# Memory-attention softmax in the second block: negated queries, a fused add-and-minimum on VectorE that also moves the scores to SBUF, and the matching waits on TensorE

A Trainium2 kernel in raw Bass, reviewed for correctness before it was run.

## The reference

~~~python
import math
import jax, jax.numpy as jnp
from jax import lax
import numpy as np
D_MODEL = 1024
BATCH = 1
SEQ = 512
DEPTH = 2
POOL_WIDTH = D_MODEL // 4
FOURIER_WIDTH = D_MODEL // 4
ATTN_WIDTH = D_MODEL // 2
POOL_WINDOWS = (2, 4, 8, 16)
N_POOL_GROUPS = len(POOL_WINDOWS)
POOL_GROUP_DIM = POOL_WIDTH // N_POOL_GROUPS
N_FOURIER_GROUPS = 4
FOURIER_GROUP_DIM = FOURIER_WIDTH // N_FOURIER_GROUPS
ATTN_HEADS = 4
ATTN_HEAD_DIM = ATTN_WIDTH // (2 * ATTN_HEADS)
ATTN_V_DIM = 2 * ATTN_HEAD_DIM
Q_BLOCK = 128
D_FF = 2816
IN_COLS = POOL_WIDTH + FOURIER_WIDTH + 3 * ATTN_WIDTH
NORM_EPS = 1e-6
def alibi_slopes(n_heads):
    return jnp.array([2.0 ** (-8.0 * (i + 1) / n_heads) for i in range(n_heads)], dtype=jnp.float32)
def lambda_init_fn(layer_idx):
    return 0.8 - 0.6 * math.exp(-0.3 * layer_idx)
def rmsnorm(x, g):
    xf = x.astype(jnp.float32)
    y = xf * lax.rsqrt(jnp.mean(xf * xf, axis=-1, keepdims=True) + NORM_EPS)
    return (y * g.astype(jnp.float32)).astype(x.dtype)
def swiglu(x, w_gate, w_up, w_down):
    return (jax.nn.silu(x @ w_gate) * (x @ w_up)) @ w_down
def pool_mixer(a, pool_w, pool_scale):
    B, S, _ = a.shape
    af = a.reshape(B, S, N_POOL_GROUPS, POOL_GROUP_DIM).astype(jnp.float32)
    prefix = jnp.concatenate(
        [jnp.zeros((B, 1, N_POOL_GROUPS, POOL_GROUP_DIM), jnp.float32), jnp.cumsum(af, axis=1)], axis=1)
    t = jnp.arange(S)
    outs = []
    for g, w in enumerate(POOL_WINDOWS):
        left = w // 2
        right = w - 1 - left
        hi = jnp.minimum(t + right + 1, S)
        lo = jnp.maximum(t - left, 0)
        pg = prefix[:, :, g]
        win_sum = jnp.take(pg, hi, axis=1) - jnp.take(pg, lo, axis=1)
        cnt = (hi - lo).astype(jnp.float32)[None, :, None]
        outs.append(win_sum / cnt - af[:, :, g])
    m = jnp.stack(outs, axis=2).astype(a.dtype)
    y = jnp.einsum('bsgc,gcd->bsgd', m, pool_w).reshape(B, S, POOL_WIDTH)
    return y * pool_scale
def fourier_mixer(f, fourier_w):
    B, S, _ = f.shape
    f4 = f.reshape(B, S, N_FOURIER_GROUPS, FOURIER_GROUP_DIM).astype(jnp.float32)
    y = jnp.real(jnp.fft.fft2(f4, axes=(1, 3), norm='ortho'))
    y = y.astype(f.dtype).reshape(B, S, FOURIER_WIDTH)
    return y @ fourier_w
def diff_attention(q, k, v, lam, lam_init, head_norm):
    B, S = q.shape[0], q.shape[1]
    n_blk = S // Q_BLOCK
    scale = ATTN_HEAD_DIM ** -0.5
    slopes = alibi_slopes(ATTN_HEADS)
    kpos = jnp.arange(S, dtype=jnp.float32)
    qb = q.reshape(B, n_blk, Q_BLOCK, ATTN_HEADS, 2, ATTN_HEAD_DIM).transpose(1, 0, 2, 3, 4, 5)
    def one_block(args):
        q_blk, i = args
        qpos = (i * Q_BLOCK + jnp.arange(Q_BLOCK)).astype(jnp.float32)
        bias = -slopes[:, None, None] * jnp.abs(qpos[:, None] - kpos[None, :])
        s = jnp.einsum('bqhjd,bkhjd->bhjqk', q_blk, k).astype(jnp.float32) * scale + bias[None, :, None]
        p = jax.nn.softmax(s, axis=-1)
        attn = p[:, :, 0] - lam.astype(jnp.float32) * p[:, :, 1]
        return jnp.einsum('bhqk,bkhe->bqhe', attn.astype(v.dtype), v)
    o = lax.map(one_block, (qb, jnp.arange(n_blk)))
    o = o.transpose(1, 0, 2, 3, 4).reshape(B, S, ATTN_HEADS, ATTN_V_DIM)
    o = rmsnorm(o, head_norm.reshape(ATTN_HEADS, ATTN_V_DIM)) * (1.0 - lam_init)
    return o.reshape(B, S, ATTN_WIDTH)
def first_inputs(seed: int = 0) -> dict:
    key = jax.random.key(seed)
    ks = jax.random.split(key, 24)
    f32 = jnp.float32
    def nrm(k, shape, fan_in):
        return jax.random.normal(k, shape, f32) * (fan_in ** -0.5)
    def gain(k, shape):
        return 1.0 + 0.05 * jax.random.normal(k, shape, f32)
    return {
        "x": jax.random.normal(ks[0], (BATCH, SEQ, D_MODEL), f32),
        "ffn1_norm": gain(ks[1], (DEPTH, D_MODEL)),
        "ffn1_w_gate": nrm(ks[2], (DEPTH, D_MODEL, D_FF), D_MODEL),
        "ffn1_w_up": nrm(ks[3], (DEPTH, D_MODEL, D_FF), D_MODEL),
        "ffn1_w_down": nrm(ks[4], (DEPTH, D_FF, D_MODEL), D_FF),
        "mix_norm": gain(ks[5], (DEPTH, D_MODEL)),
        "w_in": nrm(ks[6], (DEPTH, D_MODEL, IN_COLS), D_MODEL),
        "pool_w": nrm(ks[7], (DEPTH, N_POOL_GROUPS, POOL_GROUP_DIM, POOL_GROUP_DIM), POOL_GROUP_DIM),
        "pool_scale": gain(ks[8], (DEPTH, POOL_WIDTH)),
        "fourier_w": nrm(ks[9], (DEPTH, FOURIER_WIDTH, FOURIER_WIDTH), FOURIER_WIDTH),
        "lam_q1": 0.1 * jax.random.normal(ks[10], (DEPTH, ATTN_HEAD_DIM), f32),
        "lam_k1": 0.1 * jax.random.normal(ks[11], (DEPTH, ATTN_HEAD_DIM), f32),
        "lam_q2": 0.1 * jax.random.normal(ks[12], (DEPTH, ATTN_HEAD_DIM), f32),
        "lam_k2": 0.1 * jax.random.normal(ks[13], (DEPTH, ATTN_HEAD_DIM), f32),
        "attn_head_norm": gain(ks[14], (DEPTH, ATTN_WIDTH)),
        "w_out": nrm(ks[15], (DEPTH, D_MODEL, D_MODEL), D_MODEL),
        "ffn2_norm": gain(ks[16], (DEPTH, D_MODEL)),
        "ffn2_w_gate": nrm(ks[17], (DEPTH, D_MODEL, D_FF), D_MODEL),
        "ffn2_w_up": nrm(ks[18], (DEPTH, D_MODEL, D_FF), D_MODEL),
        "ffn2_w_down": nrm(ks[19], (DEPTH, D_FF, D_MODEL), D_FF),
        "final_norm": gain(ks[20], (D_MODEL,)),
    }
def first_block(x, ffn1_norm, ffn1_w_gate, ffn1_w_up, ffn1_w_down, mix_norm, w_in, pool_w, pool_scale,
              fourier_w, lam_q1, lam_k1, lam_q2, lam_k2, attn_head_norm, w_out,
              ffn2_norm, ffn2_w_gate, ffn2_w_up, ffn2_w_down, final_norm):
    B, S, _ = x.shape
    c0 = POOL_WIDTH
    c1 = c0 + FOURIER_WIDTH
    c2 = c1 + ATTN_WIDTH
    c3 = c2 + ATTN_WIDTH
    for l in range(DEPTH):
        h = rmsnorm(x, ffn1_norm[l])
        x = x + 0.5 * swiglu(h, ffn1_w_gate[l], ffn1_w_up[l], ffn1_w_down[l])
        h = rmsnorm(x, mix_norm[l])
        p = h @ w_in[l]
        a = p[..., :c0]
        f = p[..., c0:c1]
        q = p[..., c1:c2].reshape(B, S, ATTN_HEADS, 2, ATTN_HEAD_DIM)
        k = p[..., c2:c3].reshape(B, S, ATTN_HEADS, 2, ATTN_HEAD_DIM)
        v = p[..., c3:].reshape(B, S, ATTN_HEADS, ATTN_V_DIM)
        lam_init = lambda_init_fn(l)
        lam = (jnp.exp(jnp.sum(lam_q1[l].astype(jnp.float32) * lam_k1[l].astype(jnp.float32)))
               - jnp.exp(jnp.sum(lam_q2[l].astype(jnp.float32) * lam_k2[l].astype(jnp.float32)))
               + lam_init)
        y_pool = pool_mixer(a, pool_w[l], pool_scale[l])
        y_four = fourier_mixer(f, fourier_w[l])
        y_attn = diff_attention(q, k, v, lam, lam_init, attn_head_norm[l]).astype(x.dtype)
        y = jnp.concatenate([y_pool, y_four, y_attn], axis=-1) @ w_out[l]
        x = x + y
        h = rmsnorm(x, ffn2_norm[l])
        x = x + 0.5 * swiglu(h, ffn2_w_gate[l], ffn2_w_up[l], ffn2_w_down[l])
    return rmsnorm(x, final_norm)
HEAD_DIM = 64
N_HEADS_MOBA = 6
N_HEADS_DIL = 6
N_HEADS_MEM = 4
D_MOBA = N_HEADS_MOBA * HEAD_DIM
D_DIL = N_HEADS_DIL * HEAD_DIM
D_MEM = N_HEADS_MEM * HEAD_DIM
D_MIX = D_MOBA + D_DIL + D_MEM
D_IN = 4 * D_MOBA + 4 * D_DIL + 2 * D_MEM
N_MEM = 256
MOBA_BLOCK = 256
MOBA_TOPK = 3
MOBA_Q_CHUNK = 32
DIL_PATTERNS = ((128, 1), (512, 4), (2048, 16))
ROPE_THETA = 10000.0
EPS = 1e-6
def rms_norm(x, g):
    xf = x.astype(jnp.float32)
    y = xf * lax.rsqrt(jnp.mean(xf * xf, axis=-1, keepdims=True) + EPS)
    return (y * g.astype(jnp.float32)).astype(x.dtype)
def rope(x):
    T = x.shape[2]
    half = HEAD_DIM // 2
    inv = ROPE_THETA ** (-jnp.arange(half, dtype=jnp.float32) / half)
    ang = jnp.arange(T, dtype=jnp.float32)[:, None] * inv[None, :]
    cos, sin = jnp.cos(ang), jnp.sin(ang)
    x1 = x[..., :half].astype(jnp.float32)
    x2 = x[..., half:].astype(jnp.float32)
    out = jnp.concatenate([x1 * cos - x2 * sin, x2 * cos + x1 * sin], axis=-1)
    return out.astype(x.dtype)
def to_heads(t, n):
    B, T, _ = t.shape
    return t.reshape(B, T, n, HEAD_DIM).transpose(0, 2, 1, 3)
def from_heads(t):
    B, H, T, dh = t.shape
    return t.transpose(0, 2, 1, 3).reshape(B, T, H * dh)
def moba_attention(q, k, v):
    B, H, T, dh = q.shape
    nb = -(-T // MOBA_BLOCK)
    Tp = nb * MOBA_BLOCK
    pad = ((0, 0), (0, 0), (0, Tp - T), (0, 0))
    q, k, v = jnp.pad(q, pad), jnp.pad(k, pad), jnp.pad(v, pad)
    kb = k.reshape(B, H, nb, MOBA_BLOCK, dh)
    vb = v.reshape(B, H, nb, MOBA_BLOCK, dh)
    k_mean = jnp.mean(kb.astype(jnp.float32), axis=3)
    topk = min(MOBA_TOPK, nb - 1)
    n_chunks = Tp // MOBA_Q_CHUNK
    q_chunks = q.reshape(B, H, n_chunks, MOBA_Q_CHUNK, dh).transpose(2, 0, 1, 3, 4)
    b_ix = jnp.arange(B)[:, None, None, None]
    h_ix = jnp.arange(H)[None, :, None, None]
    scale = dh ** -0.5
    def one_chunk(args):
        ci, qc = args
        start = ci * MOBA_Q_CHUNK
        c = start // MOBA_BLOCK
        q_pos = start + jnp.arange(MOBA_Q_CHUNK)
        k_pos = c * MOBA_BLOCK + jnp.arange(MOBA_BLOCK)
        own_k = lax.dynamic_index_in_dim(kb, c, axis=2, keepdims=False)
        own_v = lax.dynamic_index_in_dim(vb, c, axis=2, keepdims=False)
        s_own = jnp.einsum('bhqd,bhkd->bhqk', qc, own_k).astype(jnp.float32) * scale
        s_own = jnp.where(k_pos[None, :] <= q_pos[:, None], s_own, -jnp.inf)
        if topk == 0:
            p = jax.nn.softmax(s_own, axis=-1).astype(vb.dtype)
            return jnp.einsum('bhqk,bhkd->bhqd', p, own_v)
        gate = jnp.einsum('bhqd,bhnd->bhqn', qc.astype(jnp.float32), k_mean)
        gate = jnp.where(jnp.arange(nb) < c, gate, -jnp.inf)
        _, idx = lax.top_k(gate, topk)
        valid = idx < c
        sel_k = kb[b_ix, h_ix, idx]
        sel_v = vb[b_ix, h_ix, idx]
        s_sel = jnp.einsum('bhqd,bhqnkd->bhqnk', qc, sel_k).astype(jnp.float32) * scale
        s_sel = jnp.where(valid[..., None], s_sel, -jnp.inf)
        s_sel = s_sel.reshape(B, H, MOBA_Q_CHUNK, topk * MOBA_BLOCK)
        p = jax.nn.softmax(jnp.concatenate([s_own, s_sel], axis=-1), axis=-1).astype(vb.dtype)
        p_own = p[..., :MOBA_BLOCK]
        p_sel = p[..., MOBA_BLOCK:].reshape(B, H, MOBA_Q_CHUNK, topk, MOBA_BLOCK)
        return (jnp.einsum('bhqk,bhkd->bhqd', p_own, own_v)
                + jnp.einsum('bhqnk,bhqnkd->bhqd', p_sel, sel_v))
    out = lax.map(one_chunk, (jnp.arange(n_chunks, dtype=jnp.int32), q_chunks))
    return out.transpose(1, 2, 0, 3, 4).reshape(B, H, Tp, dh)[:, :, :T]
def dilated_attention(q, k, v):
    B, H, T, dh = q.shape
    scale = dh ** -0.5
    outs, lses = [], []
    for window, dil in DIL_PATTERNS:
        W = window // dil
        n = -(-T // (W * dil))
        L = n * W * dil
        pad = ((0, 0), (0, 0), (0, L - T), (0, 0))
        def split(t):
            return jnp.pad(t, pad).reshape(B, H, n, W, dil, dh).transpose(0, 1, 4, 2, 3, 5)
        qs, ks, vs = split(q), split(k), split(v)
        prev = ((0, 0), (0, 0), (0, 0), (1, 0), (0, 0), (0, 0))
        k_cat = jnp.concatenate([jnp.pad(ks, prev)[:, :, :, :-1], ks], axis=4)
        v_cat = jnp.concatenate([jnp.pad(vs, prev)[:, :, :, :-1], vs], axis=4)
        s = jnp.einsum('bhrnqd,bhrnkd->bhrnqk', qs, k_cat).astype(jnp.float32) * scale
        i = jnp.arange(W)[:, None]
        j = jnp.arange(2 * W)[None, :]
        band = (j >= i) & (j <= i + W)
        first = (jnp.arange(n)[:, None, None] > 0) | (j[None] >= W)
        s = jnp.where(band[None] & first, s, -jnp.inf)
        lse = jax.nn.logsumexp(s, axis=-1)
        p = jnp.exp(s - lse[..., None]).astype(v.dtype)
        o = jnp.einsum('bhrnqk,bhrnkd->bhrnqd', p, v_cat)
        outs.append(o.transpose(0, 1, 3, 4, 2, 5).reshape(B, H, L, dh)[:, :, :T])
        lses.append(lse.transpose(0, 1, 3, 4, 2).reshape(B, H, L)[:, :, :T])
    w = jax.nn.softmax(jnp.stack(lses, axis=0), axis=0)
    o_all = jnp.stack(outs, axis=0).astype(jnp.float32)
    return jnp.einsum('pbht,pbhtd->bhtd', w, o_all).astype(q.dtype)
def memory_attention(q, k, v):
    s = jnp.einsum('bhqd,bhkd->bhqk', q, k).astype(jnp.float32) * (HEAD_DIM ** -0.5)
    p = jax.nn.softmax(s, axis=-1).astype(v.dtype)
    return jnp.einsum('bhqk,bhkd->bhqd', p, v)
def hybrid_layer(x, mem, norm_g, w_in, w_out, mem_norm_g, w_mem_kv, qk_g):
    h = rms_norm(x, norm_g)
    proj = jnp.einsum('btd,de->bte', h, w_in)
    sizes = [D_MOBA] * 4 + [D_DIL] * 4 + [D_MEM] * 2
    cuts = [int(c) for c in np.cumsum(sizes)[:-1]]
    a_q, a_k, a_v, a_g, b_q, b_k, b_v, b_g, m_q, m_g = jnp.split(proj, cuts, axis=-1)
    qa = rope(rms_norm(to_heads(a_q, N_HEADS_MOBA), qk_g[0]))
    ka = rope(rms_norm(to_heads(a_k, N_HEADS_MOBA), qk_g[1]))
    oa = from_heads(moba_attention(qa, ka, to_heads(a_v, N_HEADS_MOBA)))
    qb = rope(rms_norm(to_heads(b_q, N_HEADS_DIL), qk_g[2]))
    kb = rope(rms_norm(to_heads(b_k, N_HEADS_DIL), qk_g[3]))
    ob = from_heads(dilated_attention(qb, kb, to_heads(b_v, N_HEADS_DIL)))
    mkv = jnp.einsum('bmd,de->bme', rms_norm(mem, mem_norm_g), w_mem_kv)
    m_k, m_v = jnp.split(mkv, 2, axis=-1)
    qm = rms_norm(to_heads(m_q, N_HEADS_MEM), qk_g[4])
    km = rms_norm(to_heads(m_k, N_HEADS_MEM), qk_g[5])
    om = from_heads(memory_attention(qm, km, to_heads(m_v, N_HEADS_MEM)))
    y = jnp.concatenate([oa * jax.nn.silu(a_g), ob * jax.nn.silu(b_g), om * jax.nn.silu(m_g)], axis=-1)
    return x + jnp.einsum('bte,ed->btd', y, w_out)
def second_inputs(seed: int = 0) -> dict:
    key = jax.random.key(seed)
    ks = jax.random.split(key, 10)
    f32 = jnp.float32
    x = jax.random.normal(ks[0], (BATCH, SEQ, D_MODEL), f32)
    mem = jax.random.normal(ks[1], (BATCH, N_MEM, D_MODEL), f32)
    norm_g = 1.0 + 0.02 * jax.random.normal(ks[2], (DEPTH, D_MODEL), f32)
    w_in = jax.random.normal(ks[3], (DEPTH, D_MODEL, D_IN), f32) * D_MODEL ** -0.5
    w_out = jax.random.normal(ks[4], (DEPTH, D_MIX, D_MODEL), f32) * (D_MIX ** -0.5) / math.sqrt(2 * DEPTH)
    mem_norm_g = 1.0 + 0.02 * jax.random.normal(ks[5], (DEPTH, D_MODEL), f32)
    w_mem_kv = jax.random.normal(ks[6], (DEPTH, D_MODEL, 2 * D_MEM), f32) * D_MODEL ** -0.5
    qk_g = 1.0 + 0.02 * jax.random.normal(ks[7], (DEPTH, 6, HEAD_DIM), f32)
    return {"x": x, "mem": mem, "norm_g": norm_g, "w_in": w_in, "w_out": w_out,
            "mem_norm_g": mem_norm_g, "w_mem_kv": w_mem_kv, "qk_g": qk_g}
def second_block(x, mem, norm_g, w_in, w_out, mem_norm_g, w_mem_kv, qk_g):
    for layer in range(DEPTH):
        x = hybrid_layer(x, mem, norm_g[layer], w_in[layer], w_out[layer],
                         mem_norm_g[layer], w_mem_kv[layer], qk_g[layer])
    return x
def setup_inputs(seed=0):
    out = dict(first_inputs(seed))
    for name, value in second_inputs(seed + 1).items():
        if name != "x":
            out[name + "_2"] = value
    return out
def reference(
    x, ffn1_norm, ffn1_w_gate, ffn1_w_up, ffn1_w_down, mix_norm, w_in, pool_w, pool_scale,
    fourier_w, lam_q1, lam_k1, lam_q2, lam_k2, attn_head_norm, w_out, ffn2_norm, ffn2_w_gate,
    ffn2_w_up, ffn2_w_down, final_norm, mem_2, norm_g_2, w_in_2, w_out_2, mem_norm_g_2,
    w_mem_kv_2, qk_g_2,
):
    x = first_block(
        x, ffn1_norm, ffn1_w_gate, ffn1_w_up, ffn1_w_down, mix_norm, w_in, pool_w, pool_scale,
        fourier_w, lam_q1, lam_k1, lam_q2, lam_k2, attn_head_norm, w_out, ffn2_norm,
        ffn2_w_gate, ffn2_w_up, ffn2_w_down, final_norm,
    )
    return second_block(
        x, mem_2, norm_g_2, w_in_2, w_out_2, mem_norm_g_2, w_mem_kv_2, qk_g_2,
    )
_drawn_inputs = setup_inputs
def setup_inputs(seed=0):
    import zlib
    import numpy as np
    out = dict(_drawn_inputs(seed))
    spreads = {}
    factors = {'mem_2': 2.718, 'norm_g_2': 8.0, 'mem_norm_g_2': 8.0, 'qk_g_2': 8.0}
    for name, (base, spread) in spreads.items():
        noise = np.random.default_rng([zlib.crc32(name.encode()), seed]).standard_normal(out[name].shape)
        drawn = base * np.exp(spread * noise) if base else spread * noise
        out[name] = __import__('jax').numpy.asarray(drawn.astype(out[name].dtype))
    for name, factor in factors.items():
        out[name] = (out[name] * factor).astype(out[name].dtype)
    return out
~~~

## The kernel before

This version passed the check below.

Parts that the change does not touch are left out, as marked.

~~~python
from contextlib import ExitStack
import math
import numpy as np
import concourse.bass as bass
from concourse import mybir
F32 = mybir.dt.float32
F32R = mybir.dt.float32r
ALU = mybir.AluOpType
ACT = mybir.ActivationFunctionType
AX_X = mybir.AxisListType.X
P = 128
D = 1024
T = 512
KB = D // P
TB = T // P
LAYERS = 2
FF = 2816
FB = FF // P
PANEL = 2048
LO_PARTS = 4
EPS = 1e-6
MASKED = -1e30
UP_PANELS = FB
DOWN_PANELS = FB // 2
FFN_PANELS = UP_PANELS + DOWN_PANELS
MIX_PANELS = 12
OUT_PANELS = 4
LAYER1_PANELS = 2 * FFN_PANELS + MIX_PANELS + OUT_PANELS
GROUPS = 8
LAYER2_PANELS = 2 * GROUPS + OUT_PANELS
BASE2 = LAYERS * LAYER1_PANELS
ALL_PANELS = BASE2 + LAYERS * LAYER2_PANELS
SPARE_PANELS = 2
DOWN_ORDER = [4, 5, 6, 7, 0, 1, 2, 3]
DONE_ORDER = [0, 1, 4, 6, 7, 5, 2, 3]
# ... lines 36 to 38 left out
WARM = 6
X_PAIRS = [0, 4, 6, 2]
FIRST_PARTS = [m // 2 for m in X_PAIRS]
SUM_BANK = 4
MEAN_BLOCK = 3
HEADS1 = 4
UNITS1 = HEADS1 * TB
SLOPES = [2.0 ** (-8.0 * (i + 1) / HEADS1) for i in range(HEADS1)]
PAD = 8
WINDOWS = (2, 4, 8, 16)
TOE = 2 * T - P
G_FFN1, G_MIX, G_FFN2, G_POOL, G_HEAD, G_KEEP, G_LAM, NV1 = 0, 8, 16, 24, 26, 30, 31, 32
G_NORM, G_MEM, G_QK, NV2 = 0, 8, 16, 32
C_ID, C_MEAN, C_HALF, C_HEAD = range(4)
NC = 4 * P + 1
MIX_ORDER = (
# ... lines 55 to 66 left out
MIX_UNITS = [(kind, c, i % 4 if i < BEFORE1 else 2 + i % 2, ends) for i, (kind, c, ends) in enumerate(MIX_ORDER)]
MEAN_STEPS = {UNITS1: 0, UNITS1 + 1: 1, UNITS1 + 2: 2, UNITS1 + 5: 3}
MEAN_BANKS = (2, 3, 2, 3)
FILL_STEPS = {1: 16, 2: 17, 4: 18, 6: 19, 8: 20, 10: 21, 11: 22, 12: 23, 13: 24, 14: 25}
NORM_STEPS = {UNITS1 + 1: 0, UNITS1 + 2: 1, UNITS1 + 4: 2, UNITS1 + 7: 3}
WHOLE = ("q", "k", "v")
NORMED = ("a", "f")
NU = len(MIX_UNITS)
NORMED_BEFORE = [sum(u[0] in NORMED for u in MIX_UNITS[:i]) for i in range(NU + 1)]
SPLIT_BEFORE = [sum(u[0] not in WHOLE for u in MIX_UNITS[:i]) for i in range(NU + 1)]
READY_BEFORE = [sum(u[3] is None for u in MIX_UNITS[:i]) for i in range(NU + 1)]
READY1 = READY_BEFORE[NU]
STEPS = 8
MEM_UNITS = 2 * TB
GROUP_PAIRS = GROUPS - 2
# ... lines 82 to 98 left out
LAG_ATT = 1
LAG_TR = 2
LAG_OUT = 3
LAG_Y = 4
Y_ORDER = [6, 7, 0, 1, 2, 3, 4, 5]
# ... lines 104 to 162 left out
def build(nc, x, mem, stream, vecs, consts, dist, masks, recip, rope, out):
    ctx = ExitStack()
    with ctx:
        def sb(name, shape, dt=F32, stack=ctx):
            return stack.enter_context(nc.sbuf_tensor(name, shape, dt))
        def sem(name):
            return ctx.enter_context(nc.semaphore(name))
# ... lines 170 to 202 left out
        rope_sb = sb("rope_sb", [P, 2, T], F32, two)
        mask = sb("mask", [P, 2, T], F32, two)
        y = sb("y", [P, KB, T], F32, two)
        km = sb("km", [P, 2, 256], F32, two)
        mq = sb("mq", [P, 2, T], F32, two)
        att2 = sb("att2", [P, 2, T], F32, two)
        over = ExitStack()
# ... lines 210 to 215 left out
        qk = sb("qk", [P, 2, T], F32, two)
        prob2 = sb("prob2", [P, 2, T], F32, two)
        two.close()
        sb("region", [P, 2 * FB * T])
# ... lines 220 to 225 left out
        cst = sb("cst", [P, NC])
        vec_sb = sb("vec_sb", [P, LAYERS * (NV1 + NV2) + KB + 8])
        v1_all = vec_sb[:, 0:LAYERS * NV1]
        v2_all = vec_sb[:, LAYERS * NV1:LAYERS * (NV1 + NV2)]
        fin_g = vec_sb[:, LAYERS * (NV1 + NV2):LAYERS * (NV1 + NV2) + KB]
        lam_sb = vec_sb[0:64, LAYERS * (NV1 + NV2) + KB:LAYERS * (NV1 + NV2) + KB + 8]
        fin_sq = sb("fin_sq", [P, KB])
        fin_g2 = sb("fin_g2", [P, KB])
        nlam_all = sb("nlam_all", [P, LAYERS])
        mem_rstd = sb("mem_rstd", [P, 256])
        scale2 = sb("scale2", [P, T])
        eps2 = sb("eps2", [P, T])
        slope = sb("slope", [P, 2, T])
        turns = ExitStack()
        sq_lo = sb("sq_lo", [P, 2, T], F32R, turns)
        turns.close()
        sq = sb("sq", [P, 2, T])
        ms = sb("ms", [P, 2, T])
        guess = sb("guess", [P, 2, T])
        turns = ExitStack()
        sq_hi = sb("sq_hi", [P, 2, T], F32R, turns)
        turns.close()
        newt = sb("newt", [P, 2, T])
        hraw = sb("hraw", [P, 2, T])
        mx = sb("mx", [P, 2, 2])
        nmx = sb("nmx", [P, 2, 2])
        ssum = sb("ssum", [P, 2, 2])
        rsum = sb("rsum", [P, 2, 2])
        tok_rstd = sb("tok_rstd", [P, TB])
        tick = sb("tick", [P, 2])
        eps = cst[:, NC - 1:NC]
        half_r = sb("half_r", [P, P], F32R)
        def weights(u):
            return att2 if u % 2 else prob2
        def const(i):
            return cst[:, i * P:(i + 1) * P]
        ps = ctx.enter_context(nc.psum_tensor("ps", [P, 8, 512], F32))
        in_x = [sem(f"in_x{i}") for i in range(len(X_PAIRS))]
        in_part = [sem(f"in_part{i}") for i in range(LO_PARTS - 1)]
        in_cst = sem("in_cst")
        in_small = sem("in_small")
        in_mix = sem("in_mix")
        in_two = sem("in_two")
        raw_ready = [sem("raw_ready0"), sem("raw_ready1")]
        hi_split = sem("hi_split")
        lo_split = sem("lo_split")
        panel_done = sem("panel_done")
        x_ready = sem("x_ready")
        square_ready = sem("square_ready")
# ... lines 275 to 396 left out
        def _(pe):
            def three(dst, l_hi, l_lo, r_hi, r_lo, first, last):
                pe.matmul(dst, l_hi, r_hi, start=first, stop=False)
                pe.matmul(dst, l_hi, r_lo, start=False, stop=False)
# ... lines 401 to 666 left out
            def scores(stage, u):
                b, w = stage.block(u), slice(0, stage.widths[u])
                c = slice(P * b, P * b + P)
                for h in range(2):
                    r = slice(64 * h, 64 * h + 64)
                    if stage.memory:
                        q, k = mq[r, u // TB, c], km[r, u // TB, w]
                    else:
                        q, k = qk[r, 0, c], qk[r, 1, w]
                    mm = pe.matmul(ps[:, h, w], q, k, start=True, stop=True)
                return mm
            def outputs(stage, u):
                kbs = 2 if stage.memory else TB
                for kb in range(kbs):
                    for h in range(2):
                        r = slice(64 * h, 64 * h + 64)
                        if stage.memory:
                            c, v = slice(0, T), vm[:, kb, u // TB, h, r]
                        else:
                            c, v = slice(P * kb, T), vp[:, kb, h, r]
                        mm = pe.matmul(ps[r, 5, c], v, pt[:, h, kb, c], start=kb == 0, stop=kb == kbs - 1)
                return mm
            def attention_step(here, before, s, produce):
                unit = lagged(here, before, s, 0)
                if unit:
                    stage, u = unit
                    if s == 0 and not here.memory:
                        pe.wait_ge(hn_out, GROUPS * here.l + here.gi + 1)
                    if u and stage.memory:
                        pe.wait_ge(t_exp, stage.u0 + u)
                    elif not stage.memory:
                        pe.wait_ge(t_exp if u == 0 and before.memory else t_max, stage.u0 + u)
                    scores(stage, u).then_inc(t_scores, 1)
                unit = lagged(here, before, s, LAG_OUT)
                if unit and ends_group(unit[1]):
                    stage, u = unit
                    pe.wait_ge(t_thi, stage.u0 + u + 1)
                    if not stage.memory:
                        pe.wait_ge(v_thi, 7 * stage.l + stage.gi)
                    elif u >= TB:
                        pe.wait_ge(t_y, stage.outs0 + 1)
                    outputs(stage, u).then_inc(t_o, 1)
                unit = lagged(here, before, s, LAG_TR)
                if unit:
                    stage, u = unit
                    pe.wait_ge(t_att, stage.u0 + u + 1)
                    if not stage.memory:
                        pe.wait_ge(t_thi, stage.u0 + u)
                    elif u >= 2:
                        pe.wait_ge(t_thi, stage.u0 + u - 1)
                    for h in range(2):
                        for kb in range(stage.widths[u] // P):
                            if stage.memory:
                                n = 256 * h + P * kb
                                dst, src = ps[:, 2 + u % 2, n:n + P], att2[:, h, 256 * (u % 2) + P * kb:256 * (u % 2) + P * kb + P]
                            else:
                                att = weights(u) if stage.fast else att2
                                dst, src = ps[:, 2 + h, P * kb:P * kb + P], att[:, h, P * kb:P * kb + P]
                            mm = pe.transpose(dst, src, const(C_ID))
                    mm.then_inc(t_tr, 1)
                if here is None and s == 0:
                    turn_values(before)
                if produce:
                    produce(s)
                if here and not here.memory and not here.last and s == 3:
                    turn_values(here)
            def turn_values(stage):
# ... lines 734 to 749 left out
            def producer(l, gi):
                base = BASE2 + LAYER2_PANELS * l
                G = GROUPS * l + gi + 1
# ... lines 753 to 792 left out
            def stack2(l):
# ... lines 794 to 830 left out
                def tail(s):
                    if s == 0:
                        pe.wait_ge(t_max, UNITS2 * (l + 1))
                    for i in range(4) if s % 2 == 0 else range(4, 6):
                        out_piece(1, s // 2, i)
# ... lines 836 to 863 left out
        def _(act):
# ... lines 865 to 871 left out
            def split_after(p, s):
                act.wait_ge(panel_done, p + 1)
                split(p + 2, s)
            def guesses(src, width, done):
                w = slice(0, width)
                act.activation(guess[:, 0, w], src, ACT.Abs_reciprocal_sqrt, bias=eps)
# ... lines 878 to 887 left out
            def gained(n, gain, last_panel=None, odd=0, h_used=False, begin=False, first_up=None):
# ... lines 889 to 892 left out
                def high(i):
                    m = DONE_ORDER[i]
                    act.activation(h_hi[:, m, :], x_sb[:, m, :], ACT.Copy,
                                   scale=gain[:, m:m + 1]).then_inc(h_hi_ready, 1)
                if h_used:
                    for i in range(KB - 2):
# ... lines 899 to 922 left out
                if begin:
                    act.dma_start(mem_sb[:].rearrange("p k n -> p (k n)"), mem).then_inc(in_two, 16)
                    split(1, 1)
                    act.wait_ge(lam_mm, 1)
                    act.activation(ms[:, 1, 8:12], ps[:, 7, 0:4], ACT.Exp).then_inc(lam_exp, 1)
                    act.drain()
                if last_panel is not None:
# ... lines 930 to 938 left out
            def gained2(n, gain, last_panel, h_used):
                def square(i):
                    act.activation(y[:, i, :], x_sb[:, order_of(n)[i], :], ACT.Square).then_inc(square_ready, 1)
                def high(i):
                    m = order_of(n)[i]
                    act.activation(h_hi[:, m, :], x_sb[:, m, :], ACT.Copy,
                                   scale=gain[:, m:m + 1]).then_inc(h_hi_ready, 1)
                for i in range(KB - 2):
                    act.wait_ge(x_ready, 8 * n + i + 1)
# ... lines 948 to 956 left out
            def feed_forward(F, p0, odd, before_two=False):
# ... lines 958 to 977 left out
                for d in range(DOWN_PANELS - 1):
                    split_after(pd + d, (odd + d) % 2)
                    if before_two and d == 7:
                        load_memory()
                        act.dma_start(mask[:].rearrange("p a n -> p (a n)"), masks).then_inc(in_two, 16)
                        act.dma_start(rope_sb[:].rearrange("p a n -> p (a n)"), rope).then_inc(in_two, 16)
            def mixer1(l, p0):
                act.dma_start(dist_sb[:], dist).then_inc(in_mix, 16)
                act.dma_start(rec_sb[:].rearrange("p a n -> p (a n)"), recip).then_inc(in_mix, 16)
                def unit_high(i):
# ... lines 988 to 1003 left out
                    else:
                        dst, scale = h_hi[:, c, :], gain1(l, G_POOL)[:, c:c + 1]
                    act.activation(dst, src, ACT.Copy, scale=scale).then_inc(unit_hi, 1)
                for i in range(BEFORE1):
                    kind, c, bank, ends = MIX_UNITS[i]
# ... lines 1009 to 1014 left out
                def head_bias(h):
                    if h >= 2:
                        act.wait_ge(s_max, 2 * (UNITS1 * l + TB * (h - 1)))
                    act.activation(bias[:, h % 2, :], dist_sb[:], ACT.Copy, scale=SLOPES[h]).then_inc(bias_ready, 1)
                def head_mean(h):
                    act.wait_ge(s_osum, HEADS1 * l + h + 1)
# ... lines 1021 to 1032 left out
                for s in range(UNITS1 + 7):
# ... lines 1034 to 1047 left out
                    if s < UNITS1:
                        for j in range(2):
                            act.wait_ge(s_max, 2 * (u0 + s) + j + 1)
                            ins = act.activation(prob1[:, s % 2, j, :], prob1[:, s % 2, j, :], ACT.Exp, scale=-1.0,
                                                 bias=nmx[:, s % 2, j:j + 1], accum_out=ssum[:, s % 2, j:j + 1])
                        ins.then_inc(s_exp, 1)
                        if s % TB == 0 and s // TB + 1 < HEADS1:
# ... lines 1055 to 1070 left out
                    if s - 1 in FILL_STEPS:
                        ends = MIX_UNITS[FILL_STEPS[s - 1]][3]
                        if ends is not None:
                            split_after(p0 + ends, (ends + 1) % 2)
                    if s == 1:
# ... lines 1076 to 1078 left out
            def head_norm_in(j, bank, width, gain):
                w = slice(0, width)
                g = v2_all[:, bass.ds(gain, 1)]
                act.activation(xs[:, j, w], ps[:, bank, w], ACT.Copy, scale=g)
                act.activation(sq[:, j, w], ps[:, bank, w], ACT.Square).then_inc(hn_in, 1)
            def mean_square(i, j, bank, width):
# ... lines 1085 to 1087 left out
            def query_out(l, gi):
                G = GROUPS * l + gi
# ... lines 1090 to 1092 left out
                act.activation(xs[:, 0, :], ps[:, 6, :], ACT.Copy,
                               scale=v2_all[:, bass.ds(NV2 * l + G_QK + 2 * gi, 1)]).then_inc(xs_ready, 1)
                act.activation(sq_hi[:, 0, :], ps[:, 6, :], ACT.Square).then_inc(hn_in, 1)
            def key_out(l, gi):
                p = BASE2 + LAYER2_PANELS * l + 2 * gi
                act.wait_ge(panel_done, p + 1)
                act.activation(xs[:, 1, :], ps[:, 4, :], ACT.Copy,
                               scale=v2_all[:, bass.ds(NV2 * l + G_QK + 2 * gi + 1, 1)]).then_inc(xs_ready, 1)
                act.activation(sq[:, 1, :], ps[:, 4, :], ACT.Square)
                act.activation(sq_hi[:, 1, :], ps[:, 4, :], ACT.Square).then_inc(hn_in, 1)
# ... lines 1103 to 1106 left out
            def copy_turned(stage, u):
                kbs = stage.widths[u] // P
                act.wait_ge(t_tr, stage.u0 + u + 1)
                if u % TB == 0 and (u or not stage.memory):
                    act.wait_ge(t_o, stage.outs0 + u // TB)
                if stage.memory:
                    src = ps[:, 2 + u % 2, :].rearrange("p (h k n) -> p h k n", h=2, k=2)
                else:
                    src = ps[:, 2:4, 0:P * kbs].rearrange("p h (k n) -> p h k n", k=kbs)
                b = stage.block(u)
                act.activation(pt[:, :, 0:kbs, P * b:P * b + P], src, ACT.Copy).then_inc(t_thi, 1)
            def scale_pair(stage, u):
                w = slice(0, stage.widths[u])
                act.wait_ge(t_rsum, GROUP_PAIRS * TB * stage.l + TB * (stage.gi - 2) + u + 1)
                if not stage.fast:
                    act.wait_ge(t_tr, stage.u0 + u)
                src = weights(u) if stage.fast else prob2
                dst = weights(u) if stage.fast else att2
                for h in range(2):
                    ins = act.activation(dst[:, h, w], src[:, h, w], ACT.Copy, scale=rsum[:, u % 2, h:h + 1])
                ins.then_inc(t_att, 1)
            def exponentials(stage, u):
                act.wait_ge(t_max, stage.u0 + u + 1)
                for h in range(2):
                    if stage.memory:
                        w, src = slice(256 * (u % 2), 256 * (u % 2) + 256), ps[:, h, 0:256]
                        dst = prob2[:, h, w]
                    else:
                        w = slice(0, stage.widths[u])
                        src = dst = (weights(u) if stage.fast else prob2)[:, h, w]
                    ins = act.activation(dst, src, ACT.Exp, scale=1.0 if stage.memory else -1.0,
                                         bias=nmx[:, u % 2, h:h + 1],
                                         accum_out=ssum[:, u % 2, h:h + 1])
                ins.then_inc(t_exp, 1)
            def value_copies(stage):
                act.wait_ge(v_tr, 7 * stage.l + stage.gi)
                for h in range(2):
                    c = slice(64 * h, 64 * h + 64)
                    ins = act.activation(vp[:, :, h, c], ps[:, 5, :].rearrange("p (t n) -> p t n", t=TB)[:, :, c],
                                         ACT.Copy, scale=0.5)
                ins.then_inc(v_thi, 1)
            def root_guess(stage):
                act.wait_ge(hn_ms, 2 * (GROUPS * stage.l + stage.gi + 1) + 2)
                pair_guesses(T)
            def gate_slope(stage):
                act.wait_ge(gate_raw, 7 * stage.l + stage.gi + 1)
                act.wait_ge(gated, 7 * stage.l + stage.gi)
                act.activation(slope[:, 0, :], y[:, stage.gi - 1, :], ACT.Tanh, scale=0.5).then_inc(g_in, 1)
            def attention_step(here, before, s, produce):
                if here is None or here.fast:
                    return fast_step(here, before, s)
                if here.memory and s == 3:
                    act.wait_ge(gate_raw, 7 * here.l + 1)
                    act.activation(slope[:], y[:, 6:8, :], ACT.Tanh, scale=0.5).then_inc(g_in, 1)
                unit = lagged(here, before, s, LAG_TR)
                if unit:
                    copy_turned(*unit)
                unit = lagged(here, before, s, LAG_ATT)
                if unit and not unit[0].memory:
                    scale_pair(*unit)
                unit = lagged(here, before, s, 0)
                if unit:
                    exponentials(*unit)
                if s == 0:
                    key_out(here.l, here.gi + 1)
                    split(BASE2 + LAYER2_PANELS * here.l + 2 * here.gi + 4, 0)
                if not here.memory and s == 4:
                    value_copies(here)
                if s == 3:
# ... lines 1176 to 1182 left out
            def fast_step(here, before, s):
# ... lines 1184 to 1187 left out
                if unit:
                    copy_turned(*unit)
                if here and not here.last and s == 3:
                    gate_slope(here)
                if here:
                    exponentials(here, s)
                if here is None and s == 0:
                    value_copies(before)
                if here and not here.last:
                    if s == 0:
                        key_out(here.l, here.gi + 1)
# ... lines 1199 to 1275 left out
        def _(dve):
            rstd = guess[:, 0, :]
            def newton(width, slots=1, first=0):
# ... lines 1279 to 1283 left out
                dve.drain()
            def remainder(dst, src, hi):
                return dve.tensor_tensor(dst, src, hi.bitcast(F32), ALU.subtract)
            def low(n, i, gain):
# ... lines 1288 to 1292 left out
            def add_squares(n):
# ... lines 1294 to 1299 left out
                dve.drain()
                dve.tensor_tensor(sq[:, 0, :], ps[:, 7, :], sq[:, 0, :], ALU.add).then_inc(square_sum, 1)
            def add_first_squares():
                dve.wait_ge(square_ready, 1)
# ... lines 1304 to 1310 left out
            def add_squares2(n, weighted):
                def add(out, i, acc, w):
                    if w is None:
                        return dve.tensor_tensor(out, y[:, i, :], acc, ALU.add)
# ... lines 1315 to 1328 left out
                ins.then_inc(square_sum, 1)
            def update(done, scale, n=None, gain=None, lag=1, order=DONE_ORDER):
                for i in range(KB + lag):
                    if i < KB:
                        m = order[i]
                        dve.wait_ge(*done(i))
                        dve.scalar_tensor_tensor(out=x_sb[:, m, :], in0=ps[:, m, :], scalar=scale, in1=x_sb[:, m, :],
                                                 op0=ALU.mult, op1=ALU.add).then_inc(x_ready, 1)
                    if n is not None and 0 <= i - lag < KB:
                        low(n, i - lag, gain)
                if n is not None and n < 3 * LAYERS:
                    add_squares(n)
            def feed_forward(n, F, p0, o0, next_n, next_gain):
# ... lines 1342 to 1356 left out
                if n == 0:
# ... lines 1358 to 1363 left out
                    dve.tensor_tensor(mem_sqs[:, 0, 0:256], mem_sqs[:, 0, 0:256], mem_sqs[:, 0, 256:512],
                                      ALU.add).then_inc(mem_sq, 1)
                    two_gated(1)
                    dve.wait_ge(mem_sum, 1)
# ... lines 1368 to 1416 left out
            def mixer1(l, n, p0):
# ... lines 1418 to 1440 left out
                def unit_low(i):
# ... lines 1442 to 1454 left out
                    elif kind == "fc":
                        ins = remainder(fc_lo[:, c, :], src, fc_hi[:, c, :])
                    elif kind == "four":
                        ins = remainder(h_lo[:, 2 + c, :], src, h_hi[:, 2 + c, :])
                    else:
                        ins = dve.scalar_tensor_tensor(out=h_lo[:, c, :], in0=src,
                                                       scalar=v1_all[:, NV1 * l + G_POOL + c:NV1 * l + G_POOL + c + 1],
                                                       in1=h_hi[:, c, :].bitcast(F32), op0=ALU.mult, op1=ALU.subtract)
# ... lines 1463 to 1476 left out
                for s in range(UNITS1 + 8):
                    if s < UNITS1:
# ... lines 1479 to 1483 left out
                        for j in range(2):
                            dve.wait_ge(s_scores, 2 * (u0 + s) + j + 1)
                            dve.memset(tick[:, j:j + 1], 0.0)
                            dve.tensor_tensor_reduce(prob1[:, s % 2, j, :], ps[:, j, :],
                                                     bias[:, h % 2, T - P - P * b:2 * T - P - P * b],
                                                     1.0, 3e38, ALU.add, ALU.min, nmx[:, s % 2, j:j + 1]).then_inc(s_max, 1)
                    if s - 1 in FILL_STEPS:
                        i = FILL_STEPS[s - 1]
# ... lines 1492 to 1495 left out
                    if 1 <= s <= UNITS1:
# ... lines 1497 to 1505 left out
                        dve.scalar_tensor_tensor(out=att1[:, u % 2, :], in0=prob1[:, u % 2, 1, :],
                                                 scalar=rsum[:, u % 2, 1:2], in1=att1[:, u % 2, :],
                                                 op0=ALU.mult, op1=ALU.add).then_inc(s_att, 1)
                    if s >= 6 and (s - 6) % TB == TB - 1 and s - 6 < UNITS1 - TB:
                        h = (s - 6) // TB
                        dve.wait_ge(s_osq, HEADS1 * l + h + 1)
                        dve.tensor_copy(q_sb[:, h, :], ps[:, 6 + h % 2, :]).then_inc(s_oraw, 1)
                    if s in NORM_STEPS:
                        h = NORM_STEPS[s]
                        dve.wait_ge(s_oguess, HEADS1 * l + h + 1)
                        newton(T, first=h % 2)
                        src = q_sb[:, h, :] if h < HEADS1 - 1 else ps[:, 6 + h % 2, :]
                        dve.scalar_tensor_tensor(out=hraw[:, 0, :], in0=src, scalar=v1_all[:, NV1 * l + G_HEAD + h:NV1 * l + G_HEAD + h + 1],
                                                 in1=guess[:, h % 2, :], op0=ALU.mult, op1=ALU.mult)
                        dve.drain()
                        dve.tensor_copy(h_hi[:, 4 + h, :], hraw[:, 0, :])
                        dve.drain()
                        remainder(h_lo[:, 4 + h, :], hraw[:, 0, :], h_hi[:, 4 + h, :]).then_inc(s_y, 1)
                project_out(p0 + MIX_PANELS, 18 * l + KB - 1, n + 1, v1_all[:, NV1 * l + G_FFN2:NV1 * l + G_FFN2 + KB], KB - 2)
            def head_root(G, width):
                dve.wait_ge(hn_guess, G + 1)
                newton(width, 2)
            def head_norm(width, scales, dst):
                w = slice(0, width)
                for j in range(2):
                    ins = dve.scalar_tensor_tensor(out=dst[:, j, w], in0=xs[:, j, w], scalar=scales[j],
                                                   in1=guess[:, j, w], op0=ALU.mult, op1=ALU.mult)
                ins.then_inc(hn_out, 1)
            def minima(stage, u, before):
                b, w = stage.block(u), slice(0, stage.widths[u])
                dve.wait_ge(t_scores, stage.u0 + u + 1)
                if stage.memory:
                    dve.tensor_reduce(mx[:, u % 2, :], ps[:, 0:2, w], AX_X, ALU.max)
                    dve.drain()
                    dve.tensor_scalar(nmx[:, u % 2, :], mx[:, u % 2, :], -1.0, None, ALU.mult).then_inc(t_max, 1)
                    return
                if not stage.fast:
                    dve.wait_ge(t_att, stage.u0 + u - (u == 0 and before.memory))
                elif u == 0 and not before.fast:
                    dve.wait_ge(t_att, stage.u0)
                else:
                    dve.wait_ge(t_tr, stage.u0 + u - 1)
                dve.memset(tick[:], 0.0)
                for h in range(2):
                    ins = dve.tensor_tensor_reduce((weights(u) if stage.fast else prob2)[:, h, w], ps[:, h, w],
                                                   mask[:, stage.branch, T - P - P * b:T],
                                                   1.0, 3e38, ALU.add, ALU.min, nmx[:, u % 2, h:h + 1])
                ins.then_inc(t_max, 1)
            def sum_reciprocal(stage, u):
                o = 256 * (u % 2) if stage.memory else 0
                w = slice(o, o + stage.widths[u])
                dve.wait_ge(t_exp, stage.u0 + u + 1)
                if stage.memory and u >= 2:
                    dve.wait_ge(t_tr, stage.u0 + u - 1)
                ins = dve.reciprocal(rsum[:, u % 2, :], ssum[:, u % 2, :])
                if stage.memory:
                    dve.drain()
                    for h in range(2):
                        ins = dve.tensor_scalar(att2[:, h, w], prob2[:, h, w], rsum[:, u % 2, h:h + 1], None, ALU.mult)
                    ins.then_inc(t_att, 1)
                else:
                    ins.then_inc(t_rsum, 1)
            def gate_outputs(here, before, s):
                unit = lagged(here, before, s, LAG_Y)
                if unit and ends_group(unit[1]):
                    stage, u = unit
                    c = 6 + u // TB if stage.memory else stage.gi - 2
                    dve.wait_ge(t_o, stage.outs0 + u // TB + 1)
                    dve.tensor_tensor(y[:, c, :], y[:, c, :], ps[:, 5, :], ALU.mult).then_inc(t_y, 1)
            def gate_product(stage):
                dve.wait_ge(g_in, 7 * stage.l + stage.gi + 1)
                dve.scalar_tensor_tensor(out=y[:, stage.gi - 1, :], in0=slope[:, 0, :], scalar=1.0,
                                         in1=y[:, stage.gi - 1, :], op0=ALU.add, op1=ALU.mult).then_inc(gated, 1)
            def attention_step(here, before, s, produce):
                if here is None or here.fast:
                    return fast_step(here, before, s, produce)
                unit = lagged(here, before, s, 0)
                if unit:
                    minima(*unit, before)
                if here.memory and s == 0:
                    dve.wait_ge(panel_done, BASE2 + LAYER2_PANELS * here.l + 4)
                    for c in range(2):
# ... lines 1588 to 1591 left out
                if s == 6:
                    head_norm(T, (-0.125, 1.0), qk)
                unit = lagged(here, before, s, LAG_ATT)
                if unit:
                    sum_reciprocal(*unit)
                gate_outputs(here, before, s)
                if here.memory and s == 4:
                    dve.wait_ge(g_in, 7 * here.l + 1)
                    dve.scalar_tensor_tensor(out=y[:, 6:8, :], in0=slope[:], scalar=1.0, in1=y[:, 6:8, :],
                                             op0=ALU.add, op1=ALU.mult).then_inc(gated, 1)
                if s == STEPS - 1:
                    gate_product(here)
# ... lines 1604 to 1608 left out
            def fast_step(here, before, s, produce):
                if here and not here.last and s == 2:
                    head_ms(2 * (GROUPS * here.l + here.gi + 1) + 1, 1, 7)
                unit = lagged(here, before, s, LAG_ATT)
# ... lines 1613 to 1618 left out
            def head_ms(i, j, bank):
                dve.wait_ge(hn_mm, i + 1)
                dve.tensor_tensor(ms[:, j, :], ps[:, bank, :], eps2[:], ALU.add).then_inc(hn_ms, 1)
            def producer(l, gi):
                G = GROUPS * l + gi + 1
                p_gv = BASE2 + LAYER2_PANELS * l + 2 * (gi + 1) + 1
                more = gi + 2 < GROUPS
                def rotate(j):
# ... lines 1627 to 1629 left out
                    dve.drain()
                    dve.tensor_tensor(xs[:, j, :], xs[:, j, :], hraw[:, 1, :], ALU.add).then_inc(hn_rot, 1)
                def square_low(j):
                    dve.wait_ge(hn_in, 2 * G + j + 1)
# ... lines 1634 to 1637 left out
                def step(s):
# ... lines 1639 to 1650 left out
                    if s == 5:
                        head_root(G, T)
                def fast(s):
                    if s == 0:
                        square_low(0)
# ... lines 1656 to 1662 left out
                    if s == 3:
                        head_root(G, T)
                        head_norm(T, (-0.125, 1.0), qk)
                return step if more else fast
            def values_in(p_gv):
                dve.wait_ge(panel_done, p_gv + 1)
# ... lines 1669 to 1677 left out
            def stack2(l):
# ... lines 1679 to 1684 left out
                head_root(g0, 256)
                head_norm(256, (1.0, 1.0), km)
                dve.wait_ge(mean_ready, n + 1)
                if l == 0:
                    dve.tensor_scalar(prob2[:, 1, :], ps[:, 6, :], EPS, None, ALU.add)
                    dve.drain()
                    dve.scalar_tensor_tensor(out=prob2[:, 0, :], in0=prob2[:, 1, :], scalar=EPS, in1=ps[:, 4, :],
                                             op0=ALU.mult, op1=ALU.add).then_inc(scale_in, 1)
                else:
                    dve.tensor_scalar(prob2[:, 0, :], ps[:, 6, :], EPS, None, ALU.add).then_inc(scale_in, 1)
                dve.drain()
                dve.tensor_scalar(eps2[:], prob2[:, 0, :], EPS, None, ALU.mult)
                dve.drain()
                head_ms(2 * g0 + 2, 0, 5)
                dve.wait_ge(scale_guess, l + 1)
                a, b = slice(0, 2 - l), slice(2, 4 - l)
                dve.scalar_tensor_tensor(out=y[:, b, :], in0=prob2[:, a, :], scalar=0.5, in1=y[:, b, :],
                                         op0=ALU.mult, op1=ALU.mult)
                dve.drain()
                dve.scalar_tensor_tensor(out=scale2[:], in0=y[:, 2, :], scalar=1.5, in1=att2[:, 0, :],
                                         op0=ALU.subtract, op1=ALU.mult, reverse0=True)
                if l == 0:
                    dve.scalar_tensor_tensor(out=y[:, 5, :], in0=y[:, 3, :], scalar=1.5, in1=att2[:, 1, :],
                                             op0=ALU.subtract, op1=ALU.mult, reverse0=True)
                dve.drain()
                head_ms(2 * g0 + 3, 1, 7)
                head_root(g0 + 1, T)
                head_norm(T, (0.125, 0.125), mq)
                def split_y(i):
                    k = Y_ORDER[i]
                    dve.drain()
                    if i < 6:
                        dve.wait_ge(h_part, 2 * l + i // 3 + 1)
                    else:
                        dve.wait_ge(panel_done, p0 + 2 * GROUPS)
                    dve.tensor_copy(h_hi[:, i, :], y[:, k, :])
                    dve.drain()
                    remainder(h_lo[:, i, :], y[:, k, :], h_hi[:, i, :]).then_inc(y_ready, 1)
                def beside_last(s):
                    if s == 0:
                        values_in(p0 + 2 * GROUPS - 1)
                    if s == 1:
                        gate_product(Stage(l, GROUPS - 2, 1))
                    for i in range(2 * s, min(2 * s + 2, KB - 1)):
                        split_y(i)
                run_stages(l, attention_step, producer, beside_last,
                           lambda s: split_y(KB - 1) if s == LAG_Y - 1 else None)
                if l + 1 < LAYERS:
                    dve.wait_ge(t_o, GROUPS * (l + 1))
                    memory_norm(l + 1)
                    dve.memset(vm[:], 0.0)
                    project_out(p0 + 2 * GROUPS, 18 * LAYERS + OUT_PANELS * l, n + 1,
# ... lines 1737 to 1816 left out
def kernel(**inputs):
# ... lines 1818 to 1842 left out
    args = [nc.dram_tensor(f"in_{k}", a.shape, mybir.dt.from_np(a.dtype), kind="ExternalInput").ap()
            for k, a in arrays.items()]
    args.append(nc.dram_tensor("out_x", (P, KB, T), F32, kind="ExternalOutput").ap())
# ... lines 1846 to 1851 left out
~~~

## The change

The memory stage is to use the same softmax form as the masked stages. Queries are scaled by -0.125, so one `tensor_tensor_reduce` per head copies the negated scores from PSUM to `prob2` and leaves their minimum, which is minus the row maximum, in `nmx`. ScalarE then takes the exponential in place in SBUF with scale -1. Banks 0 and 1 are therefore free once VectorE has read them, so TensorE can wait on `t_max` instead of `t_exp`, and `mx`, the separate negation and its drain go away.

~~~diff
--- before.py
+++ after.py
@@ -246,9 +246,8 @@
         sq_hi = sb("sq_hi", [P, 2, T], F32R, turns)
         turns.close()
         newt = sb("newt", [P, 2, T])
         hraw = sb("hraw", [P, 2, T])
-        mx = sb("mx", [P, 2, 2])
         nmx = sb("nmx", [P, 2, 2])
         ssum = sb("ssum", [P, 2, 2])
         rsum = sb("rsum", [P, 2, 2])
         tok_rstd = sb("tok_rstd", [P, TB])
@@ -691,12 +690,10 @@
                 if unit:
                     stage, u = unit
                     if s == 0 and not here.memory:
                         pe.wait_ge(hn_out, GROUPS * here.l + here.gi + 1)
-                    if u and stage.memory:
-                        pe.wait_ge(t_exp, stage.u0 + u)
-                    elif not stage.memory:
-                        pe.wait_ge(t_exp if u == 0 and before.memory else t_max, stage.u0 + u)
+                    if u or not stage.memory:
+                        pe.wait_ge(t_max, stage.u0 + u)
                     scores(stage, u).then_inc(t_scores, 1)
                 unit = lagged(here, before, s, LAG_OUT)
                 if unit and ends_group(unit[1]):
                     stage, u = unit
@@ -1127,15 +1124,11 @@
                 ins.then_inc(t_att, 1)
             def exponentials(stage, u):
                 act.wait_ge(t_max, stage.u0 + u + 1)
                 for h in range(2):
-                    if stage.memory:
-                        w, src = slice(256 * (u % 2), 256 * (u % 2) + 256), ps[:, h, 0:256]
-                        dst = prob2[:, h, w]
-                    else:
-                        w = slice(0, stage.widths[u])
-                        src = dst = (weights(u) if stage.fast else prob2)[:, h, w]
-                    ins = act.activation(dst, src, ACT.Exp, scale=1.0 if stage.memory else -1.0,
+                    o = 256 * (u % 2) if stage.memory else 0
+                    prob = (weights(u) if stage.fast else prob2)[:, h, o:o + stage.widths[u]]
+                    ins = act.activation(prob, prob, ACT.Exp, scale=-1.0,
                                          bias=nmx[:, u % 2, h:h + 1],
                                          accum_out=ssum[:, u % 2, h:h + 1])
                 ins.then_inc(t_exp, 1)
             def value_copies(stage):
@@ -1534,11 +1527,13 @@
             def minima(stage, u, before):
                 b, w = stage.block(u), slice(0, stage.widths[u])
                 dve.wait_ge(t_scores, stage.u0 + u + 1)
                 if stage.memory:
-                    dve.tensor_reduce(mx[:, u % 2, :], ps[:, 0:2, w], AX_X, ALU.max)
-                    dve.drain()
-                    dve.tensor_scalar(nmx[:, u % 2, :], mx[:, u % 2, :], -1.0, None, ALU.mult).then_inc(t_max, 1)
+                    dve.memset(tick[:], 0.0)
+                    for h in range(2):
+                        ins = dve.tensor_tensor_reduce(prob2[:, h, 256 * (u % 2):256 * (u % 2) + 256], ps[:, h, w],
+                                                       mask[:, 0, w], 1.0, 3e38, ALU.add, ALU.min, nmx[:, u % 2, h:h + 1])
+                    ins.then_inc(t_max, 1)
                     return
                 if not stage.fast:
                     dve.wait_ge(t_att, stage.u0 + u - (u == 0 and before.memory))
                 elif u == 0 and not before.fast:
@@ -1708,9 +1703,9 @@
                                              op0=ALU.subtract, op1=ALU.mult, reverse0=True)
                 dve.drain()
                 head_ms(2 * g0 + 3, 1, 7)
                 head_root(g0 + 1, T)
-                head_norm(T, (0.125, 0.125), mq)
+                head_norm(T, (-0.125, -0.125), mq)
                 def split_y(i):
                     k = Y_ORDER[i]
                     dve.drain()
                     if i < 6:
~~~

## The check

The check is the build for the chip, then a run in the instruction-level simulator with its race detector on. The run must end, and the outputs must be finite and agree with the reference within bounds. The ways it can end:

A. it passes
B. a data race: two accesses to the same memory (SBUF, PSUM or DRAM) that nothing orders, a PSUM bank conflict among them
C. a semaphore race: a wait that different increments can meet, or an increment or clear that is not ordered with a wait and can change what the wait sees
D. deadlock or hang: instructions wait on each other for ever, whether the build finds the cycle, the simulator stops, or the run times out
E. NaN or inf turns up in an output or on the way
F. wrong values: finite, but they differ from the reference by more than the check allows
G. a read of memory that was never written or still holds another tile's data, or an access out of bounds
H. the build refuses the kernel: no space, an operand or instruction that the hardware rules do not allow, or a check of the builder such as low-precision accumulation
I. the chip stops the program with an error

## The review, before the run

**Signs and numerics.** `head_norm(T, (-0.125, -0.125), mq)` negates both query slots. The only visible reader of `mq` is `scores`. Negation is exact, so PSUM holds -s. The reduce gives `nmx = min(-s + 0) = -max(s)`, and the activation computes `exp(-1·(-s) + nmx) = exp(s - max)`. The values match the old path, including the sums in `ssum`. The start value 3e38 is safe under `min`.

**The mask operand.** `mask[:, 0, w]` with `w = 0:256` must add zero. The masked stages read `mask[:, branch, T - P - P*b:T]`, so column x stands for distance p + 384 - x. For T = 512 and block 256, MoBA is plain causal attention: the second block always selects the first. Columns up to 384 are then unmasked, so 0:256 is zero if branch 0 is MoBA. The pairs 0–2 before 3–5 and `Stage(l, GROUPS - 2, 1)` for a dilated pair support that.

**Is the mask loaded in time?** This place deserves the least trust. The memory stage now reads `mask` earlier than any code did before, and no wait is added. The load is issued during the last feed-forward together with `load_memory()` and `rope`, the latter two also in flight. The mask and rope loads count on `in_two`, and the early memory load does too. VectorE must read the reloaded memory in `memory_norm(0)` before keys exist. If that load counts on `in_two`, only the full total is an unambiguous wait, and it covers the mask. If VectorE first waits for the total in `rotate`, `minima` at step 0 would race with the DMA. That wait is not shown.

**PSUM banks 0 and 1.** The writer is `scores(u)` and the only reader is now `minima`. For u ≥ 1, `pe.wait_ge(t_max, stage.u0 + u)` means minima 0..u-1 are done. For the first masked unit, `t_max >= u0` covers all eight memory minima. Unit 0 of the memory stage has no wait, as before. `t_max` still rises once per unit, on the second reduce, so 8 + 24 = 32 per layer and `UNITS2 * (l + 1)` still hold.

**`prob2` slots.** Minima(u) writes slot u%2. Exponentials(u) waits `t_max >= u0+u+1`. `sum_reciprocal(u)` waits `t_exp` at step u+1. Minima(u+2) follows in VectorE order, so neither ScalarE's access nor VectorE's own read is overtaken. The VectorE read followed by a VectorE write, with a `memset` between, appears in mixer 1 on `prob1`.

At the start, VectorE has passed `scale_guess`, so ScalarE's reads of `prob2` are over. At the end, the first masked unit writes from column 0 while unit 7 holds 256:512. That constraint existed before the change.

**`nmx`, `ssum`, `rsum`.** Reuse of `nmx` after two units is still covered by the `t_exp` wait in `sum_reciprocal` at the previous step. The removed drain ordered only `mx` against its negation. `reciprocal` keeps its own drain before `rsum` is read.

**Looser TensorE order.** TensorE no longer sees exp(u-1) at step u. Transposes still wait `t_att` (and so `t_exp`), and `t_thi` guards banks 2 and 3 from u = 2. By step 2 `t_att` implies exp(0) and all earlier ScalarE work. The producer code also runs in masked stages, where TensorE waits on `t_max`, so it cannot depend on the old wait there. Waits only become weaker, so no new cycle arises.

**Shapes and build.** Output, PSUM input and mask slices are all [128, 256]. The memory stage runs the non-fast step, so `prob2` is chosen. One PSUM and one SBUF input is the form already used. The tick `memset` after the wait is kept. Removing `mx` frees space, and no remaining visible line names it.

Chances: A 0.80, B 0.11, C 0.01, D 0.01, E 0.01, F 0.03, G 0.01, H 0.01, I 0.01.

Forecast: A

## The result

The version failed with a data race.

~~~text
RaceCondition: Single-core race (core 0)
WRITE(prob2) without proper synchronization with prior op READ(prob2) which is DVE instruction #1183, but this WRITE is only synchronized with DVE instructions through #1182.
Prior Instruction I-12466 : DVE TensorScalarPtr out=[dt.float32@att2_set+256:[[1024, 128], [1, 256]]] in=[dt.float32@prob2_set+256:[[1024, 128], [1, 256]], dt.float32@rsum_set+2:[[4, 128], [1, 1]]] op0=AluOpType.mult reverse0=False op1=AluOpType.bypass reverse1=False apply_transpose=False is_tensor_scalar_addr=False is_scalar_tensor_tensor=False is_tensor_tensor_scan=False negate_second_output=False 
Current Instruction I-12474 : DVE TENSOR_TENSOR_REDUCE_ADD_MIN out=[dt.float32@prob2_set+256:[[1024, 128], [1, 256]], dt.float32@nmx_set+2:[[4, 128], [1, 1]]] in=[dt.float32@ps_set:[[4096, 128], [1, 256]], dt.float32@mask_set:[[1024, 128], [1, 256]], 300000000000000000000000000000000000000, 1] isa_opcode=174 verify=True op_name=TENSOR_TENSOR_REDUCE_ADD_MIN rd1_en=True subdim=0 shape=CustomDveShape.TTSS imm2=0.0 row=1 perf_max=0 stateful=False 
~~~

## The repair

A later version passed the same check. Against the failing version:

~~~diff
--- before.py
+++ after.py
@@ -1523,18 +1523,19 @@
                 for j in range(2):
                     ins = dve.scalar_tensor_tensor(out=dst[:, j, w], in0=xs[:, j, w], scalar=scales[j],
                                                    in1=guess[:, j, w], op0=ALU.mult, op1=ALU.mult)
                 ins.then_inc(hn_out, 1)
             def minima(stage, u, before):
                 b, w = stage.block(u), slice(0, stage.widths[u])
                 dve.wait_ge(t_scores, stage.u0 + u + 1)
                 if stage.memory:
                     dve.memset(tick[:], 0.0)
+                    dve.drain()
                     for h in range(2):
                         ins = dve.tensor_tensor_reduce(prob2[:, h, 256 * (u % 2):256 * (u % 2) + 256], ps[:, h, w],
                                                        mask[:, 0, w], 1.0, 3e38, ALU.add, ALU.min, nmx[:, u % 2, h:h + 1])
                     ins.then_inc(t_max, 1)
                     return
                 if not stage.fast:
                     dve.wait_ge(t_att, stage.u0 + u - (u == 0 and before.memory))
                 elif u == 0 and not before.fast:
                     dve.wait_ge(t_att, stage.u0)
~~~

## Why

**The fault.** The change moves the first write of a `prob2` slot in each memory unit from ScalarE to VectorE, and on the reported trip nothing orders that write after VectorE's own earlier read of the slot. In the memory stage `minima` now writes `prob2[:, h, 256 * (u % 2):256 * (u % 2) + 256]`. Two units earlier, `sum_reciprocal` read the same slot in `dve.tensor_scalar(att2[:, h, w], prob2[:, h, w], rsum[:, u % 2, h:h + 1], None, ALU.mult)`.

**The message.** The prior instruction reads `prob2_set+256` with `rsum_set+2`, so it is head 0 of an odd unit in `sum_reciprocal`. The current one writes `prob2_set+256` and `nmx_set+2` from `ps_set` at offset 0, so it is head 0 of a later odd unit in `minima`. Both are VectorE instructions. Let the reader be unit u and the writer unit u+2.

**Order in the code:**
- At step u+1, VectorE runs `minima(u+1)`. Later in that step `sum_reciprocal(u)` issues the reciprocal, a drain and two `tensor_scalar` reads.
- At step u+2, `minima(u+2)` comes before the next `sum_reciprocal`. It waits on `t_scores`, clears `tick` and issues the reduce.

The last drain before the reads is the one after the reciprocal. That fits "only synchronized with DVE instructions through #1182" when the read is #1183.

**The `t_scores` wait does not help.** `scores(u+2)` waits for `t_max >= u0 + u + 2`, which `minima(u+1)` raises, and that lies before the reads. TensorE's last earlier transposes are those of unit u-1, behind `t_att >= u0 + u`, which `sum_reciprocal(u-1)` raises. `sum_reciprocal(u)` raises `t_att` to u0+u+1, and only the transposes of unit u wait for that. They come after `scores(u+2)` within TensorE's step. The chain is one unit short.

**Before the change.** The memory branch of `minima` did not touch `prob2`. ScalarE wrote the slot in `exponentials`, after `act.wait_ge(t_max, stage.u0 + u + 1)`. That increment came from a VectorE instruction that followed both the reads and a drain. Deleting the drain and moving the write to VectorE left no drain in `minima` in front of the write, and its `t_scores` wait does not cover the reads.

**The repair.** It is a single line, `dve.drain()`, after `dve.memset(tick[:], 0.0)` and before the reduces. The drain waits until VectorE is idle, so both `tensor_scalar` reads of unit u have finished before either head's slot is written. This is real ordering and does not merely silence the check. The drain also covers the `memset`, and nothing in the report makes that necessary.

The repaired version passes with every other part of the change in place. The negated `mq`, `scale=-1.0`, the zero mask columns with their load time, the TensorE wait on `t_max` and the removal of `mx` therefore did not have to be undone for the check to pass. A narrower alternative is a wait in the memory branch for `t_att >= stage.u0 + u - 1` from u = 2 on (not run).

**Not settled.** The report does not say which odd unit or which layer was hit. It also does not say why no even slot was reported first; drains in producer work between steps could cover some trips. Head 1 has the same pattern, but the report names only head 0.

## On a chip

No harm on a chip is shown. The Trainium skill's VectorE page says that the next op does not start until the pipe empties, unless it is not held, and its measured stale results are reads after writes, which one intervening op already removed. Here a later op writes what an earlier one read, with the `memset` and head 1's `tensor_scalar` between, a case the page does not measure, so real damage looks unlikely but is not excluded (not run).

## The review in hindsight

The step that went wrong is "Minima(u+2) follows in VectorE order, so neither ScalarE's access nor VectorE's own read is overtaken." The ScalarE half holds, through the `t_exp` wait in `sum_reciprocal`. For VectorE's own read it took issue order on one engine as ordering of memory accesses. The review traced the right pair of instructions and then closed the case for that read without naming a wait or a drain.

The code argues against that assumption. `sum_reciprocal` drains between the reciprocal and its use. The masked path of `minima`, on the first unit after a memory stage, executes `dve.wait_ge(t_att, stage.u0 + u - (u == 0 and before.memory))`. That is a wait on a count VectorE itself raised in the memory stage, placed before `prob2` is written again.

"The removed drain ordered only `mx` against its negation" was also too narrow, because the drain also stood between the `prob2` reads and the `t_max` increment that released the slot's next writer. The `prob1` comparison named a similar access pattern but no ordering line.

The only race that the review left open was the one on the mask load. The repaired version passes with that load untouched.

## What to carry to other kernels

When a change moves the write of a reused buffer onto the engine that also reads it, look for a drain, or a semaphore wait that proves the last read has finished, ahead of the new write, because the race detector did not accept VectorE's program order here. Count the wait chain down to the exact unit: here `t_scores` proved the previous `minima` and the scaling of unit u-1, one unit short of the read at risk. Before deleting a drain, list every earlier access that it separated from later work, not only the pair of instructions next to it.
